# A change to a kernel

A Trainium2 kernel in raw Bass. Each change is traced through the code before it is run; then its result is given, and at the end why.

## The inputs

From the reference program:

~~~python
D_MODEL = 1024
BATCH = 1
SEQ = 512
DEPTH = 1
HEAD_DIM = 64
SB_HEADS = 8
DIL_GROUPS = ((128, 1), (512, 4), (2048, 16))
DIL_KV_HEADS = 4
DIL_Q_HEADS = DIL_KV_HEADS * len(DIL_GROUPS)
D_FF = 2816
ROPE_THETA = 10000.0
RMS_EPS = 1e-6
Q_BLOCK = 128
SB_W = SB_HEADS * HEAD_DIM
DQ_W = DIL_Q_HEADS * HEAD_DIM
DKV_W = DIL_KV_HEADS * HEAD_DIM
IN_SIZES = (SB_W, SB_W, SB_W, DQ_W, DKV_W, DKV_W, 2 * D_MODEL)
IN_WIDTH = SB_W * 3 + DQ_W + 2 * DKV_W + 2 * D_MODEL
kernel_name = "hybrid_stickbreak_dilated_macaron"
_drawn_inputs = setup_inputs
def setup_inputs(seed: int = 0) -> dict:
    key = jax.random.key(seed)
    ks = jax.random.split(key, 20)
    def w(k, shape, fan_in):
        return jax.random.normal(k, shape, jnp.float32) * fan_in ** -0.5
    def gain(k, shape):
        return 1.0 + 0.05 * jax.random.normal(k, shape, jnp.float32)
    L = DEPTH
    return {
        "x": jax.random.normal(ks[0], (BATCH, SEQ, D_MODEL), jnp.float32),
        "g_ffn1": gain(ks[1], (L, D_MODEL)),
        "w1_a": w(ks[2], (L, D_MODEL, D_FF), D_MODEL),
        "w3_a": w(ks[3], (L, D_MODEL, D_FF), D_MODEL),
        "w2_a": w(ks[4], (L, D_FF, D_MODEL), D_FF),
        "g_mix": gain(ks[5], (L, D_MODEL)),
        "w_in": w(ks[6], (L, D_MODEL, IN_WIDTH), D_MODEL),
        "b_gate": 0.01 * jax.random.normal(ks[7], (L, 2 * D_MODEL), jnp.float32),
        "w_sb_out": w(ks[8], (L, SB_W, D_MODEL), SB_W),
        "w_dil_out": w(ks[9], (L, DKV_W, D_MODEL), DKV_W),
        "w_o": w(ks[10], (L, D_MODEL, D_MODEL), D_MODEL),
        "g_ffn2": gain(ks[11], (L, D_MODEL)),
        "w1_b": w(ks[12], (L, D_MODEL, D_FF), D_MODEL),
        "w3_b": w(ks[13], (L, D_MODEL, D_FF), D_MODEL),
        "w2_b": w(ks[14], (L, D_FF, D_MODEL), D_FF),
        "g_final": gain(ks[15], (D_MODEL,)),
    }
def setup_inputs(seed=0):
    import zlib
    import numpy as np
    out = dict(_drawn_inputs(seed))
    spreads = {}
    factors = {'b_gate': 31.981, 'g_ffn2': 3.006}
    for name, (base, spread) in spreads.items():
        noise = np.random.default_rng([zlib.crc32(name.encode()), seed]).standard_normal(out[name].shape)
        drawn = base * np.exp(spread * noise) if base else spread * noise
        out[name] = __import__('jax').numpy.asarray(drawn.astype(out[name].dtype))
    for name, factor in factors.items():
        out[name] = (out[name] * factor).astype(out[name].dtype)
    return out
~~~

## The kernel

This version passes the check below. Parts that the changes do not touch are left out, as marked.

~~~python
from contextlib import ExitStack
import numpy as np
import concourse.bass as bass
from concourse import mybir
P = 128
SEQ = 512
D = 1024
KD = D // P
FF = 2816
NF = FF // P
CHUNKS = ((0, 8), (8, 8), (16, 6))
HD = 64
SB_PAIRS = 4
DL_PAIRS = 2
NG = 3
DIL = 4
BLK = SEQ // P
EPS = 1e-6
NEG = -1e30
RING = 4
FFN_UNITS = 3 * NF + 2
FFN_A = 0
MIX = 2 * NF + len(CHUNKS) * KD
MIX_UNITS = 3 * SB_PAIRS + (NG + 2) * DL_PAIRS
GATE = MIX + MIX_UNITS
END = GATE + KD
WO = END + 3 * KD
FFN_B = WO + KD
UNITS = FFN_B + 2 * NF + len(CHUNKS) * KD
DL_FILL = (2, 1, 2, 1, 2, 1, 2, 2, 1, 2, 1, 2, 1, 2, 1, 2)
END_COLS = ((0, 1024), (1024, 512), (1536, 256))
SB_BANKS = (((1, 0), (3, 384)), ((2, 0),), ((0, 0),))
SB_WIDTH = (512, 256, 512)
SB_AT = (0, 512, 768)
def chunk_base(base, c):
    return base + sum(2 * n + KD for _, n in CHUNKS[:c])
def unit_width(u):
    for base in (FFN_A, FFN_B):
        for c, (_, n) in enumerate(CHUNKS):
            at = chunk_base(base, c) + 2 * n
            if at <= u < at + KD:
                return n * P
    if END <= u < WO:
        return END_COLS[(u - END) % 3][1]
    return KD * P
def sb_block(i):
    for b, parts in enumerate(SB_BANKS):
        for blk, col in parts:
            if blk == i:
                return b, col
# ... lines 51 to 54 left out
    def fill(n):
        for _ in range(n):
            half, u = halves.pop(0)
            s.append((half, u))
            if half == "Ua" and MIX < u <= GATE:
                s.append(("fin", u - 1))
            if half == "Ub" and u >= GATE:
                held.append(u)
        if ("dpv", 1) in s:
            while held:
                s.append(("gate", held.pop(0)))
# ... lines 66 to 97 left out
MIX_STEPS = mix_schedule()
FINS = [w for kind, w in MIX_STEPS if kind == "fin"]
def mix_kind(u):
    n = u - MIX
    if n < 3 * SB_PAIRS:
        return ("q", "k", "v")[n % 3], n // 3, 0
    n -= 3 * SB_PAIRS
    g = n % (NG + 2)
    return ("rq" if g < NG else ("rk", "rv")[g - NG]), n // (NG + 2), min(g, NG - 1)
ROPES = [u for u in FINS if mix_kind(u)[0] in ("rq", "rk")]
TURNED = [u for u in FINS if mix_kind(u)[0] not in ("q", "k")]
def build(nc, A, out):
    F32, F32R, BF16 = mybir.dt.float32, mybir.dt.float32r, mybir.dt.bfloat16
    ALU, ACT, AX = mybir.AluOpType, mybir.ActivationFunctionType, mybir.AxisListType
    ctx = ExitStack()
    with ctx:
        def sb(name, shape, dt=F32, where=ctx):
            return where.enter_context(nc.sbuf_tensor(name, shape, dt))
        def sem(name):
            return ctx.enter_context(nc.semaphore(name))
        x = sb("x", [P, KD, SEQ])
        xg_hi = sb("xg_hi", [P, KD, SEQ], F32R)
        xg_lo = sb("xg_lo", [P, KD, SEQ], F32R)
        w_raw = sb("w_raw", [P, RING, KD * P])
        w_hi = sb("w_hi", [P, RING, KD * P], F32R)
        w_lo = sb("w_lo", [P, RING, KD * P], F32R)
        rstd = sb("rstd", [P, SEQ])
        gains = sb("gains", [P, 4, KD])
        bias = sb("bias", [P, 2, KD])
        hbias = sb("hbias", [P, 2, KD])
        ones = sb("ones", [P, P])
# ... lines 129 to 131 left out
        identf = sb("identf", [P, P])
# ... lines 133 to 136 left out
        mask_g0 = sb("mask_g0", [P, DIL, SEQ], BF16)
        mask_g12 = sb("mask_g12", [P, 2 * P], BF16)
        rope1 = sb("rope1", [P, SEQ])
        rope2 = sb("rope2", [P, SEQ])
        roped = sb("roped", [P, SEQ])
        stats = sb("stats", [P, 2, 4])
        mean = rope1
        with ExitStack() as ffn:
            ssum = sb("ssum", [P, SEQ], F32, ffn)
            sq = sb("sq", [P, 2, SEQ], F32, ffn)
            hid_hi = sb("hid_hi", [P, 8, SEQ], F32R, ffn)
            hid_lo = sb("hid_lo", [P, 8, SEQ], F32R, ffn)
            gate = sb("gate", [P, 2, SEQ], F32, ffn)
            act_gate = sb("act_gate", [P, 2, SEQ], F32, ffn)
# ... lines 151 to 170 left out
                def dl_buffers(jp, where):
                    dq_hi[jp] = sb(f"dq_hi{jp}", [P, NG, SEQ], F32R, where)
                    dq_lo[jp] = sb(f"dq_lo{jp}", [P, NG, SEQ], F32R, where)
                    dk_hi[jp] = sb(f"dk_hi{jp}", [P, SEQ], F32R, where)
                    dk_lo[jp] = sb(f"dk_lo{jp}", [P, SEQ], F32R, where)
                    dv_hi[jp] = sb(f"dv_hi{jp}", [P, DIL, P], F32R, where)
                    dv_lo[jp] = sb(f"dv_lo{jp}", [P, DIL, P], F32R, where)
# ... lines 178 to 192 left out
        acc = [ctx.enter_context(nc.psum_tensor(f"acc{i}", [P, SEQ], F32)) for i in range(RING)]
        pair_bank = ctx.enter_context(nc.psum_tensor("pair_bank", [P, 2 * SEQ], F32))
        bank = [pair_bank[:, 0:SEQ], pair_bank[:, SEQ:2 * SEQ]]
        bank += [ctx.enter_context(nc.psum_tensor(f"bank{i}", [P, SEQ], F32))[:] for i in (2, 3)]
        x_loaded = [sem(f"x_loaded{k}") for k in range(KD)]
        const_loaded = sem("const_loaded")
        w_loaded = [sem(f"w_loaded{i}") for i in range(RING)]
        whi_done = sem("whi_done")
        wlo_done = sem("wlo_done")
        unit_done = sem("unit_done")
        acc_read = [sem(f"acc_read{i}") for i in range(RING)]
        consts_made = sem("consts_made")
        sq_done = sem("sq_done")
        xg_hi_done = sem("xg_hi_done")
        xg_lo_done = sem("xg_lo_done")
        sum_done = sem("sum_done")
        gains_loaded = sem("gains_loaded")
        hbias_made = sem("hbias_made")
        sumsq_done = sem("sumsq_done")
        mean_done = sem("mean_done")
        rms_done = sem("rms_done")
        rstd_done = sem("rstd_done")
        silu_done = sem("silu_done")
        prod_done = sem("prod_done")
        hid_hi_done = sem("hid_hi_done")
        hid_lo_done = sem("hid_lo_done")
        raw_done = sem("raw_done")
        turned = sem("turned")
        rope_step = sem("rope_step")
# ... lines 222 to 245 left out
        merge_step = sem("merge_step")
        mg_hi_done = sem("mg_hi_done")
        mg_lo_done = sem("mg_lo_done")
        y_ready = sem("y_ready")
        out_stored = sem("out_stored")
        N_CONST = 10
        def reads(u0, i):
            n = len([u for u in range(u0 % RING, u0, RING) if not MIX <= u < GATE])
            return n + i
        block = ctx.enter_context(nc.Block())
        @block.sync
        def _(sp):
            def load(u0, i, src):
                s = u0 % RING
                if u0 >= RING:
                    sp.wait_ge(wlo_done, 4 * i + (u0 - RING + 1))
                sp.dma_start(w_raw[:, s, 0:src.shape[-1]], src).then_inc(w_loaded[s], 16)
            def ffn(base, w13, w2, first):
                for c, (f0, n) in enumerate(CHUNKS):
                    u = chunk_base(base, c)
                    i0 = 0
                    if first and c == 0:
                        i0 = 1
                    if i0 == 1:
                        u += RING
                    with sp.Fori(0, n // 2 - i0) as i:
                        for j in range(4):
                            load(u + j, i, w13[4 * i + (2 * f0 + 4 * i0 + j)])
                    u += 4 * (n // 2 - i0)
                    for m in range(KD):
                        load(u + m, 0, w2[m, :, f0 * P:(f0 + n) * P])
            sp.dma_start(gains[:], A["gains"]).then_inc(gains_loaded, 16)
            for k in range(KD):
                sp.dma_start(x[:, k, :], A["xT"][:, k, :]).then_inc(x_loaded[k], 16)
                if k < RING:
                    load(k, 0, A["w13a"][k])
            for t, name in ((bias, "bias"), (cos, "cos"), (sin, "sin"), (rot, "rot"), (identf, "identf"),
                            (trif, "trif"), (identb, "identb"), (mask_sb, "mask_sb"), (mask_g0, "mask_g0"),
                            (mask_g12, "mask_g12")):
                dst = t if name == "trif" else t[:]
                if name[0:4] == "mask" or name == "identb":
                    dst = dst.bitcast(mybir.dt.uint16)
                sp.dma_start(dst, A[name]).then_inc(const_loaded, 16)
            ffn(FFN_A, A["w13a"], A["w2a"], True)
            with sp.Fori(0, (MIX_UNITS - 2) // 4) as i:
                for j in range(4):
                    load(MIX + j, i, A["wmix"][4 * i + j])
            for u in range(GATE - 2, GATE):
                load(u, 0, A["wmix"][u - MIX])
            with sp.Fori(0, KD // 4) as i:
                for j in range(4):
                    load(GATE + j, i, A["wgate"][4 * i + j])
            with sp.Fori(0, KD // 4) as i:
                for j in range(12):
                    c, n = END_COLS[j % 3]
                    load(END + j, 3 * i, A["wend"][4 * i + j // 3, :, c:c + n])
            with sp.Fori(0, KD // 4) as i:
                for j in range(4):
                    load(WO + j, i, A["wo"][4 * i + j])
            ffn(FFN_B, A["w13b"], A["w2b"], False)
            for m in range(KD):
                sp.wait_ge(y_ready, m + 1)
                sp.dma_start(out[:, m, :], x[:, m, :]).then_inc(out_stored, 16)
            sp.wait_ge(out_stored, 16 * KD)
        @block.scalar
        def _(act):
            def split_hi(u0, i, width):
                s = u0 % RING
                act.wait_ge(w_loaded[s], 16 * i + 16 * (u0 // RING + 1))
                if u0 >= RING:
                    act.wait_ge(unit_done, 4 * i + (u0 - RING + 1))
                act.activation(w_hi[:, s, 0:width], w_raw[:, s, 0:width], ACT.Copy).then_inc(whi_done, 1)
            def square(m, n):
                if m >= 3:
                    act.wait_ge(sum_done, (KD - 1) * n + m - 2)
                dst = sq[:, m % 2, :] if m else ssum[:]
                act.activation(dst, x[:, m, :], ACT.Square).then_inc(sq_done, 1)
            def rms(n):
                act.wait_ge(mean_done, n + 1)
                act.activation(mean[:], mean[:], ACT.Sqrt).then_inc(rms_done, 1)
            def up_pair(base, fbase, c, i, tail, n_norm=None):
                for j in (0, 1):
                    u = base + 2 * j
                    for v in (u + 2, u + 3):
                        split_hi(v, i, unit_width(v) if tail else KD * P)
                    if n_norm is not None and j == 0:
                        rms(n_norm)
                    act.wait_ge(acc_read[u % RING], reads(u, i) + 1)
                    act.activation(act_gate[:, j, :], gate[:, j, :], ACT.Silu).then_inc(silu_done, 1)
                    act.wait_ge(prod_done, 2 * i + (fbase + j + 1))
                    act.activation(hid_hi[:, 2 * i + (j + c), :], prod[:, j, :], ACT.Copy).then_inc(hid_hi_done, 1)
            def ffn(base, fb, n_norm, n_next):
                for c, (f0, n) in enumerate(CHUNKS):
                    u = chunk_base(base, c)
                    lastpair = 1 if c == len(CHUNKS) - 1 else 0
                    lo = 1 if c == 0 else 0
                    if lo:
                        up_pair(u, fb + f0, 0, 0, True, n_norm)
                    with act.Fori(lo, n // 2 - lastpair) as i:
                        up_pair(u, fb + f0, 0, i, False)
                    if lastpair:
                        i = n // 2 - 1
                        up_pair(u + 4 * i, fb + f0 + 2 * i, 2 * i, 0, True)
                    u += 2 * n
                    for m in range(KD):
                        if u + m + 2 < UNITS:
                            split_hi(u + m + 2, 0, unit_width(u + m + 2))
                        if c == len(CHUNKS) - 1:
                            act.wait_ge(acc_read[(u + m) % RING], reads(u + m, 0) + 1)
                            square(m, n_next)
            split_hi(0, 0, KD * P)
            for k in range(KD):
                act.wait_ge(x_loaded[k], 16)
                square(k, 0)
                if k == 3:
                    split_hi(1, 0, KD * P)
            act.preload_act_table_set("silu_and_others")
            ffn(FFN_A, 0, 0, 1)
            for kind, w in MIX_STEPS:
                if kind == "Ua":
                    split_hi(w + 2, 0, unit_width(w + 2))
                elif kind == "norm":
                    rms(w)
# ... lines 369 to 374 left out
                elif kind == "fin":
# ... lines 376 to 398 left out
                    if what == "rq" and g == 0 and pair == 1:
                        act.wait_ge(pv_done, 2 * SB_PAIRS)
                    act.activation(dst, src, ACT.Copy).then_inc(op_hi_done, 1)
                elif kind == "scores":
                    for b in range(3):
# ... lines 404 to 406 left out
                        if w:
                            act.wait_ge(a_split, 3 * (w - 1) + b + 1)
                        act.activation(e, bank[b][:, 0:SB_WIDTH[b]], ACT.Abs).then_inc(soft_step, 1)
                        act.wait_ge(soft_step, 3 * t + 1)
                        act.activation(e, e, ACT.Exp, scale=-1.0).then_inc(soft_step, 1)
# ... lines 412 to 420 left out
                elif kind == "y":
                    rows = slice(HD * (w % 2), HD * (w % 2) + HD)
                    act.wait_ge(pv_done, w + 1)
                    act.activation(ys_hi[rows, w // 2, :], bank[3][rows, :], ACT.Copy).then_inc(ys_hi_done, 1)
                elif kind == "dscores":
                    n = DIL * w[0] + w[1]
# ... lines 427 to 434 left out
                elif kind == "dturn":
# ... lines 436 to 440 left out
                    act.activation(pT_hi[:, :, r * P:(r + 1) * P], bank[2].rearrange("p (b c) -> p b c", b=DIL),
                                   ACT.Copy).then_inc(pt_hi_done, 1)
                elif kind == "dy":
                    rows = slice(HD * (w % 2), HD * (w % 2) + HD)
                    act.wait_ge(dpv_done, w + 1)
                    act.activation(yd_hi[rows, w // 2, :].rearrange("c (p r) -> c r p", r=DIL),
                                   bank[3][rows, :].rearrange("c (r p) -> c r p", r=DIL),
                                   ACT.Copy).then_inc(yd_hi_done, 1)
            for i in range(KD // 4):
                for j in range(12):
# ... lines 451 to 456 left out
                                       bias=hbias[:, 1, m:m + 1]).then_inc(gate_done, 1)
                    if j % 3 == 2:
                        act.wait_ge(merge_step, m + 1)
                        act.activation(mg_hi[:, m, :], part[:, 0, :], ACT.Copy, scale=0.5).then_inc(mg_hi_done, 1)
            for m in range(KD):
                split_hi(WO + m + 2, 0, KD * P)
                act.wait_ge(acc_read[(WO + m) % RING], reads(WO + m, 0) + 1)
                square(m, 2)
            act.preload_act_table_set("silu_and_others")
            ffn(FFN_B, NF, 2, 3)
            rms(3)
        @block.vector
        def _(dve):
            def split_lo(u0, i, width):
                s = u0 % RING
                dve.wait_ge(whi_done, 4 * i + (u0 + 1))
                if u0 >= RING:
                    dve.wait_ge(unit_done, 4 * i + (u0 - RING + 1))
                dve.tensor_tensor(w_lo[:, s, 0:width], w_raw[:, s, 0:width], w_hi[:, s, 0:width].bitcast(F32),
                                  ALU.subtract).then_inc(wlo_done, 1)
            def prep(m, n):
                g = gains[:, n, m:m + 1]
                dve.tensor_scalar(xg_hi[:, m, :], x[:, m, :], g, None, ALU.mult).then_inc(xg_hi_done, 1)
                dve.wait_ge(xg_hi_done, KD * n + m + 1)
                dve.scalar_tensor_tensor(xg_lo[:, m, :], x[:, m, :], g, xg_hi[:, m, :].bitcast(F32),
                                         ALU.mult, ALU.subtract).then_inc(xg_lo_done, 1)
            def add_square(m, n):
                if m:
                    dve.wait_ge(sq_done, KD * n + m + 1)
                    if m > 1:
                        dve.wait_ge(sum_done, (KD - 1) * n + m - 1)
                    dve.tensor_tensor(ssum[:], ssum[:], sq[:, m % 2, :], ALU.add).then_inc(sum_done, 1)
            def norm(n):
                dve.wait_ge(sumsq_done, n + 1)
                dve.tensor_scalar(mean[:], bank[0], 1.0 / D, EPS, ALU.mult, ALU.add).then_inc(mean_done, 1)
                dve.wait_ge(rms_done, n + 1)
                dve.reciprocal(rstd[:], mean[:]).then_inc(rstd_done, 1)
                dve.wait_ge(rstd_done, n + 1)
            def up_pair(base, fbase, c, i, tail, n_norm=None):
                for j in (0, 1):
                    u = base + 2 * j
                    for v in (u + 2, u + 3):
                        split_lo(v, i, unit_width(v) if tail else KD * P)
                    if n_norm is not None and j == 0:
                        norm(n_norm)
                    for t, dst in ((0, gate), (1, up)):
                        s = (u + t) % RING
                        dve.wait_ge(unit_done, 4 * i + (u + t + 1))
                        dve.tensor_tensor(dst[:, j, :], acc[s][:], rstd[:], ALU.mult).then_inc(acc_read[s], 1)
                    dve.wait_ge(silu_done, 2 * i + (fbase + j + 1))
                    dve.wait_ge(acc_read[s], reads(u + 1, i) + 1)
                    dve.tensor_tensor(prod[:, j, :], act_gate[:, j, :], up[:, j, :], ALU.mult).then_inc(prod_done, 1)
                    dve.wait_ge(hid_hi_done, 2 * i + (fbase + j + 1))
                    dve.tensor_tensor(hid_lo[:, 2 * i + (j + c), :], prod[:, j, :],
                                      hid_hi[:, 2 * i + (j + c), :].bitcast(F32), ALU.subtract).then_inc(hid_lo_done, 1)
            def update_x(u, m, scale):
                s = u % RING
                dve.wait_ge(unit_done, u + 1)
                dve.scalar_tensor_tensor(x[:, m, :], acc[s][:], scale, x[:, m, :], ALU.mult,
                                         ALU.add).then_inc(acc_read[s], 1)
                return s, reads(u, 0)
            def ffn(base, fb, n_norm, n_next):
                for c, (f0, n) in enumerate(CHUNKS):
                    u = chunk_base(base, c)
                    lastpair = 1 if c == len(CHUNKS) - 1 else 0
                    lo = 1 if c == 0 else 0
                    if lo:
                        up_pair(u, fb + f0, 0, 0, True, n_norm)
                    with dve.Fori(lo, n // 2 - lastpair) as i:
                        up_pair(u, fb + f0, 0, i, False)
                    if lastpair:
                        i = n // 2 - 1
                        up_pair(u + 4 * i, fb + f0 + 2 * i, 2 * i, 0, True)
                    u += 2 * n
                    for m in range(KD):
                        if u + m + 2 < UNITS:
                            split_lo(u + m + 2, 0, unit_width(u + m + 2))
                        s, before = update_x(u + m, m, 0.5)
                        if c == len(CHUNKS) - 1:
                            if n_next < 3:
                                dve.wait_ge(acc_read[s], before + 1)
                                prep(m, n_next)
                            add_square(m, n_next)
            def take_out(w):
                what, pair, g = mix_kind(w)
                if w - 2 >= MIX:
                    dve.wait_ge(op_lo_done, w - 2 - MIX + 1)
                dve.wait_ge(unit_done, w + 1)
                if what == "q":
                    dve.scalar_tensor_tensor(raw[:, w % 2, :], acc[w % RING][:], HD ** -0.5, rstd[:], ALU.mult,
                                             ALU.mult).then_inc(raw_done, 1)
                elif what == "rv":
                    dve.tensor_tensor(raw[:, w % 2, :].rearrange("c (r p) -> c p r", r=DIL),
                                      acc[w % RING][:].rearrange("c (p r) -> c p r", r=DIL),
                                      rstd[:].rearrange("c (p r) -> c p r", r=DIL), ALU.mult).then_inc(raw_done, 1)
                else:
                    dve.tensor_tensor(raw[:, w % 2, :], acc[w % RING][:], rstd[:], ALU.mult).then_inc(raw_done, 1)
            dve.memset(ones[:], 1.0).then_inc(consts_made, 1)
            dve.wait_ge(gains_loaded, 16)
            split_lo(0, 0, KD * P)
            for k in range(KD):
                dve.wait_ge(x_loaded[k], 16)
                prep(k, 0)
                add_square(k, 0)
                if k == 3:
                    split_lo(1, 0, KD * P)
            dve.wait_ge(const_loaded, 16 * N_CONST)
            dve.tensor_scalar(hbias[:], bias[:], 0.5, None, ALU.mult).then_inc(hbias_made, 1)
            dve.memset(negones[:].bitcast(F32), -1.0).then_inc(consts_made, 1)
            dve.tensor_copy(tri[:], trif).then_inc(consts_made, 1)
            dve.wait_ge(consts_made, 3)
            ffn(FFN_A, 0, 0, 1)
            for kind, w in MIX_STEPS:
# ... lines 570 to 574 left out
                elif kind == "gate":
                    dve.wait_ge(unit_done, w + 1)
                    dve.wait_ge(dpv_done, 2)
                    dve.tensor_tensor(gsb[:, w - GATE, :], acc[w % RING][:], rstd[:],
                                      ALU.mult).then_inc(acc_read[w % RING], 1)
                elif kind == "Ub":
                    if MIX < w < GATE:
                        take_out(w)
                elif kind == "fin":
# ... lines 584 to 587 left out
                    if what in "qk":
                        hi, lo = (sq_hi, sq_lo) if what == "q" else (sk_hi, sk_lo)
                        dve.wait_ge(op_hi_done, fin)
                        dve.tensor_tensor(lo[:, pair % 2, :], src, hi[:, pair % 2, :].bitcast(F32),
                                          ALU.subtract).then_inc(op_lo_done, 1)
                    elif what in ("rq", "rk"):
                        t = 3 * ROPES.index(w)
                        if t:
                            dve.wait_ge(op_lo_done, n)
                        dve.wait_ge(raw_done, fin)
                        dve.tensor_tensor(rope1[:], src, cos[:], ALU.mult).then_inc(rope_step, 1)
                        dve.wait_ge(turned, TURNED.index(w) + 1)
                        dve.tensor_tensor(rope2[:], acc[w % RING][:], sin[:], ALU.mult).then_inc(rope_step, 1)
                        dve.wait_ge(rope_step, t + 2)
                        dve.tensor_tensor(roped[:].rearrange("c (r p) -> c p r", r=DIL),
                                          rope1[:].rearrange("c (p r) -> c p r", r=DIL),
                                          rope2[:].rearrange("c (p r) -> c p r", r=DIL),
                                          ALU.add).then_inc(rope_step, 1)
                        hi = dq_hi[pair][:, g, :] if what == "rq" else dk_hi[pair][:]
                        lo = dq_lo[pair][:, g, :] if what == "rq" else dk_lo[pair][:]
# ... lines 608 to 670 left out
                elif kind == "dlo":
# ... lines 672 to 676 left out
                    dve.tensor_tensor(pT_lo[:, :, r * P:(r + 1) * P], bank[2].rearrange("p (b c) -> p b c", b=DIL),
                                      pT_hi[:, :, r * P:(r + 1) * P].bitcast(F32), ALU.subtract).then_inc(pt_split, 1)
                elif kind == "dy":
                    rows = slice(HD * (w % 2), HD * (w % 2) + HD)
                    dve.wait_ge(yd_hi_done, w + 1)
                    natural = lambda t: t[rows, w // 2, :].rearrange("c (p r) -> c r p", r=DIL)
                    dve.tensor_tensor(natural(yd_lo), bank[3][rows, :].rearrange("c (r p) -> c r p", r=DIL),
                                      natural(yd_hi).bitcast(F32), ALU.subtract).then_inc(yd_done, 1)
            for i in range(KD // 4):
                for j in range(12):
# ... lines 687 to 689 left out
                    split_lo(v, 0, unit_width(v))
                    dve.wait_ge(unit_done, 12 * i + (u + 1))
                    if j % 3 == 0:
                        dve.tensor_tensor(gdl[:, j // 3 % 2, :], acc[s][:], rstd[:], ALU.mult).then_inc(acc_read[s], 1)
                    elif j % 3 == 1:
                        if m:
                            dve.wait_ge(mg_lo_done, m)
                        dve.scalar_tensor_tensor(part[:, 0, :], gsb[:, m, :], 1.0, acc[s][:], ALU.add,
                                                 ALU.mult).then_inc(acc_read[s], 1)
                    else:
                        dve.wait_ge(gate_done, m + (KD + 1))
                        dve.scalar_tensor_tensor(part[:, 1, :], gdl[:, j // 3 % 2, :], 1.0, acc[s][:], ALU.add,
                                                 ALU.mult).then_inc(acc_read[s], 1)
                        dve.wait_ge(acc_read[s], reads(u, 3 * i) + 1)
                        dve.wait_ge(acc_read[(u - 1) % RING], reads(u - 1, 3 * i) + 1)
                        dve.tensor_tensor(part[:, 0, :], part[:, 0, :], part[:, 1, :], ALU.add).then_inc(merge_step, 1)
                        dve.wait_ge(merge_step, m + 1)
                        dve.wait_ge(mg_hi_done, m + 1)
                        dve.scalar_tensor_tensor(mg_lo[:, m, :], part[:, 0, :], 0.5, mg_hi[:, m, :].bitcast(F32),
                                                 ALU.mult, ALU.subtract).then_inc(mg_lo_done, 1)
            for m in range(KD):
                split_lo(WO + m + 2, 0, KD * P)
                s, before = update_x(WO + m, m, 1.0)
                dve.wait_ge(acc_read[s], before + 1)
                prep(m, 2)
                add_square(m, 2)
            ffn(FFN_B, NF, 2, 3)
            norm(3)
            for m in range(KD):
                dve.scalar_tensor_tensor(x[:, m, :], x[:, m, :], gains[:, 3, m:m + 1], rstd[:], ALU.mult,
                                         ALU.mult).then_inc(y_ready, 1)
        @block.tensor
        def _(pe):
            def product(o, w_h, w_l, r_h, r_l, first, last, check=False):
                pe.matmul(o, w_h, r_h, start=first, stop=False, skip_group_check=check)
                pe.matmul(o, w_h, r_l, start=False, stop=False, skip_group_check=check)
                return pe.matmul(o, w_l, r_h, start=False, stop=last, skip_group_check=check)
            def bank_free(u0, i):
                last = u0 - RING
                if last < 0:
                    return
                if not MIX <= last < GATE:
                    pe.wait_ge(acc_read[u0 % RING], reads(u0, i))
                    return
                kind = mix_kind(last)[0]
                if kind in ("q", "k"):
                    pe.wait_ge(raw_done, last - MIX + 1)
                elif kind in ("rq", "rk"):
                    pe.wait_ge(rope_step, 3 * ROPES.index(last) + 2)
                else:
                    pe.wait_ge(op_lo_done, last - MIX + 1)
            def unit(u0, i, rhs, ks, before=None, half=None):
                s = u0 % RING
                n = len(ks)
                lo, hi = {None: (0, n), 0: (0, n // 2), 1: (n // 2, n)}[half]
                if half != 1:
                    pe.wait_ge(wlo_done, 4 * i + (u0 + 1))
                    bank_free(u0, i)
                for k in range(lo, hi):
                    if before:
                        before(k)
                    r_h, r_l = rhs(ks[k])
                    mm = product(acc[s][:], w_hi[:, s, k * P:(k + 1) * P], w_lo[:, s, k * P:(k + 1) * P], r_h, r_l,
                                 k == 0, k == n - 1)
                if half != 0:
                    mm.then_inc(unit_done, 1)
            xg = lambda k: (xg_hi[:, k, :], xg_lo[:, k, :])
            hid = lambda k: (hid_hi[:, k, :], hid_lo[:, k, :])
            K8 = list(range(KD))
            def norm(n):
                pe.wait_ge(sum_done, (KD - 1) * (n + 1))
                pe.matmul(bank[0], ones[:], ssum[:], start=True, stop=True).then_inc(sumsq_done, 1)
            def ffn(base, fb, n_norm):
                for c, (f0, n) in enumerate(CHUNKS):
                    u = chunk_base(base, c)
                    lo = 0
                    if c == 0:
                        lo = 1
                        unit(u, 0, xg, K8, lambda k: pe.wait_ge(xg_lo_done, KD * n_norm + k + 1))
                        norm(n_norm)
                        for j in (1, 2, 3):
                            unit(u + j, 0, xg, K8)
                    with pe.Fori(lo, n // 2) as i:
                        for j in range(4):
                            unit(u + j, i, xg, K8)
                    u += 2 * n
                    ks = list(range(n))
                    for m in range(4):
                        unit(u + m, 0, hid, ks, (lambda k: pe.wait_ge(hid_lo_done, fb + f0 + k + 1)) if m == 0 else None)
                    for m in range(4, 8):
                        unit(u + m, 0, hid, ks)
            pe.wait_ge(consts_made, 1)
            ffn(FFN_A, 0, 0)
            for kind, w in MIX_STEPS:
                if kind == "Ua":
                    unit(w, 0, xg, K8, (lambda k: pe.wait_ge(xg_lo_done, KD + k + 1)) if w == MIX else None, half=0)
                elif kind == "Ub":
                    unit(w, 0, xg, K8, (lambda k: pe.wait_ge(xg_lo_done, KD + k + 1)) if w == MIX else None, half=1)
                elif kind == "norm":
                    norm(w)
                elif kind == "fin":
# ... lines 791 to 794 left out
                    if what in ("rq", "rk"):
                        pe.matmul(acc[w % RING][:], rot[:], raw[:, w % 2, :], start=True, stop=True).then_inc(turned, 1)
                    else:
                        for b in range(BLK):
                            mm = pe.transpose(acc[w % RING][:, b * P:(b + 1) * P], raw[:, w % 2, b * P:(b + 1) * P],
                                              identf[:])
                        mm.then_inc(turned, 1)
                elif kind == "scores":
                    hp, a = w // 2, w % 2
                    rows = slice(HD * a, HD * a + HD)
                    pe.wait_ge(op_lo_done, 3 * hp + 2)
                    if w == 0:
                        pe.wait_ge(mean_done, 2)
                        pe.wait_ge(consts_made, 3)
                        pe.wait_ge(const_loaded, 16 * N_CONST)
# ... lines 810 to 847 left out
                elif kind == "dscores":
# ... lines 849 to 863 left out
                    pe.matmul(bank[1][:, 0:2 * P], identb[:], mask_g12[:], start=False, stop=True,
                              skip_group_check=True).then_inc(ds_done, 1)
                elif kind == "dturn":
                    j, r = w
# ... lines 868 to 871 left out
                    for b in range(DIL):
                        mm = pe.transpose(bank[2][:, b * P:(b + 1) * P], prob[:, n % 2, b * P:(b + 1) * P], identf[:])
                    mm.then_inc(pt_turned, 1)
                elif kind == "dpv":
                    jp = w // 2
# ... lines 877 to 882 left out
                    for b in range(DIL):
                        mm = product(bank[3], dv_hi[jp][:, b, :], dv_lo[jp][:, b, :],
                                     pT_hi[:, b, :], pT_lo[:, b, :], b == 0, b == DIL - 1)
                    mm.then_inc(dpv_done, 1)
            ys = lambda k: (ys_hi[:, k, :], ys_lo[:, k, :])
            yd = lambda k: (yd_hi[:, k, :], yd_lo[:, k, :])
# ... lines 889 to 894 left out
                    unit(END + j + 1, 3 * i, ys, K8[0:SB_PAIRS])
                    unit(END + j + 2, 3 * i, yd, K8[0:DL_PAIRS])
            for m in range(KD):
                unit(WO + m, 0, lambda k: (mg_hi[:, k, :], mg_lo[:, k, :]), K8,
                     (lambda k: pe.wait_ge(mg_lo_done, k + 1)) if m == 0 else None)
            ffn(FFN_B, NF, 2)
            norm(3)
def constants():
    half = HD // 2
    inv = (np.float32(10000.0) ** (-np.arange(half, dtype=np.float32) / np.float32(half))).astype(np.float32)
    ang = (np.arange(SEQ, dtype=np.float32)[:, None] * inv[None, :]).astype(np.float32).T
    row = np.arange(P) % half
    d = np.arange(P)
    rot = np.zeros((P, P), np.float32)
    low = d % HD < half
    rot[d[low] + half, d[low]] = -1.0
    rot[d[~low] - half, d[~low]] = 1.0
    i = np.arange(P)
    t = DIL * i[:, None, None, None] + np.arange(DIL)[None, :, None, None]
    s = DIL * i[None, None, None, :] + np.arange(DIL)[None, None, :, None]
    ok0 = (t - s >= 0) & (t - s <= P)
    back = i[:, None] - i[None, :]
    ok12 = np.concatenate([back >= 0, (back >= 0) & (back % 4 == 0)], 1)
    def bf16_bits(v):
        return (np.asarray(v, np.float32).view(np.uint32) >> 16).astype(np.uint16)
    return {
        "cos": np.cos(ang.astype(np.float64)).astype(np.float32)[row],
        "sin": np.sin(ang.astype(np.float64)).astype(np.float32)[row],
        "rot": rot,
        "identf": np.eye(P, dtype=np.float32),
        "trif": -(i[:, None] >= i[None, :]).astype(np.float32),
        "identb": bf16_bits(np.eye(P)),
        "mask_sb": bf16_bits(np.where(i[:, None] < i[None, :], 0.0, NEG)),
        "mask_g0": bf16_bits(np.where(ok0, 0.0, NEG)).reshape(P, DIL, SEQ),
        "mask_g12": bf16_bits(np.where(ok12, 0.0, NEG)),
    }
def kernel(**inputs):
# ... lines 932 to 934 left out
    def units(w):
        k, m = w.shape
        return w.reshape(k // P, P, m // P, P).transpose(2, 1, 0, 3).reshape(m // P, P, k)
    def pairs(w1, w3):
        return np.stack([units(w1), units(w3)], 1).reshape(2 * NF, P, D)
    win = units(a["w_in"][0])
    SBT, DQT = SB_PAIRS, NG * DL_PAIRS
# ... lines 942 to 950 left out
    cols = lambda v: v.reshape(-1, P).T
# ... lines 952 to 962 left out
    A = {n: nc.dram_tensor("in_" + n, v.shape, mybir.dt.from_np(v.dtype), kind="ExternalInput").ap()
         for n, v in arrays.items()}
    out = nc.dram_tensor("out", (P, KD, SEQ), mybir.dt.float32, kind="ExternalOutput").ap()
# ... lines 966 to 970 left out
~~~

## The check

Each version is built for the chip and then run in the instruction-level simulator with its race detector on. The run must end, and the outputs must be finite and agree with the reference within bounds. A version can fail by a data race, a semaphore race, a deadlock, NaN or inf, wrong values, a read of memory that it has not written, or a refusal by the build. The simulator fills memory that was never written with NaN and refuses most reads of bytes that still belong to an earlier tile.

## Change 1, to the kernel above

~~~diff
--- before.py
+++ after.py
@@ -28,6 +28,10 @@
 FFN_B = WO + KD
 UNITS = FFN_B + 2 * NF + len(CHUNKS) * KD
 DL_FILL = (2, 1, 2, 1, 2, 1, 2, 2, 1, 2, 1, 2, 1, 2, 1, 2)
+START_STEPS = ([("x", 0)] + [("w", (u, 0)) for u in range(RING)] + [("x", k) for k in range(1, KD // 2)]
+               + [("w", (0, 1)), ("sq", 0), ("sq", 1)] + [("x", k) for k in range(KD // 2, KD)]
+               + [("sq", 2), ("w", (1, 1)), ("sq", 3), ("sq", 4), ("w", (2, 1)), ("sq", 5), ("sq", 6),
+                  ("w", (3, 1)), ("sq", 7)])
 END_COLS = ((0, 1024), (1024, 512), (1536, 256))
 SB_BANKS = (((1, 0), (3, 384)), ((2, 0),), ((0, 0),))
 SB_WIDTH = (512, 256, 512)
@@ -140,7 +144,9 @@
         rope2 = sb("rope2", [P, SEQ])
         roped = sb("roped", [P, SEQ])
         stats = sb("stats", [P, 2, 4])
+        col = sb("col", [P, BLK])
         mean = rope1
+        diag = rope2
         with ExitStack() as ffn:
             ssum = sb("ssum", [P, SEQ], F32, ffn)
             sq = sb("sq", [P, 2, SEQ], F32, ffn)
@@ -197,6 +203,9 @@
         x_loaded = [sem(f"x_loaded{k}") for k in range(KD)]
         const_loaded = sem("const_loaded")
         w_loaded = [sem(f"w_loaded{i}") for i in range(RING)]
+        half_loaded = [sem(f"half_loaded{i}") for i in range(RING)]
+        half_hi_done = sem("half_hi_done")
+        half_lo_done = sem("half_lo_done")
         whi_done = sem("whi_done")
         wlo_done = sem("wlo_done")
         unit_done = sem("unit_done")
@@ -212,6 +221,8 @@
         mean_done = sem("mean_done")
         rms_done = sem("rms_done")
         rstd_done = sem("rstd_done")
+        diag_done = sem("diag_done")
+        spread_done = sem("spread_done")
         silu_done = sem("silu_done")
         prod_done = sem("prod_done")
         hid_hi_done = sem("hid_hi_done")
@@ -249,6 +260,8 @@
         y_ready = sem("y_ready")
         out_stored = sem("out_stored")
         N_CONST = 10
+        def half_cols(half):
+            return slice(half * KD * P // 2, (half + 1) * KD * P // 2)
         def reads(u0, i):
             n = len([u for u in range(u0 % RING, u0, RING) if not MIX <= u < GATE])
             return n + i
@@ -275,10 +288,12 @@
                     for m in range(KD):
                         load(u + m, 0, w2[m, :, f0 * P:(f0 + n) * P])
             sp.dma_start(gains[:], A["gains"]).then_inc(gains_loaded, 16)
-            for k in range(KD):
-                sp.dma_start(x[:, k, :], A["xT"][:, k, :]).then_inc(x_loaded[k], 16)
-                if k < RING:
-                    load(k, 0, A["w13a"][k])
+            for kind, w in START_STEPS:
+                if kind == "x":
+                    sp.dma_start(x[:, w, :], A["xT"][:, w, :]).then_inc(x_loaded[w], 16)
+                elif kind == "w":
+                    sp.dma_start(w_raw[:, w[0], half_cols(w[1])],
+                                 A["w13a"][w[0], :, half_cols(w[1])]).then_inc((w_loaded if w[1] else half_loaded)[w[0]], 16)
             for t, name in ((bias, "bias"), (cos, "cos"), (sin, "sin"), (rot, "rot"), (identf, "identf"),
                             (trif, "trif"), (identb, "identb"), (mask_sb, "mask_sb"), (mask_g0, "mask_g0"),
                             (mask_g12, "mask_g12")):
@@ -312,8 +327,7 @@
             def split_hi(u0, i, width):
                 s = u0 % RING
                 act.wait_ge(w_loaded[s], 16 * i + 16 * (u0 // RING + 1))
-                if u0 >= RING:
-                    act.wait_ge(unit_done, 4 * i + (u0 - RING + 1))
+                act.wait_ge(unit_done, 4 * i + (u0 - RING + 1))
                 act.activation(w_hi[:, s, 0:width], w_raw[:, s, 0:width], ACT.Copy).then_inc(whi_done, 1)
             def square(m, n):
                 if m >= 3:
@@ -327,9 +341,11 @@
                 for j in (0, 1):
                     u = base + 2 * j
                     for v in (u + 2, u + 3):
-                        split_hi(v, i, unit_width(v) if tail else KD * P)
+                        if n_norm != 0 or v >= RING:
+                            split_hi(v, i, unit_width(v) if tail else KD * P)
                     if n_norm is not None and j == 0:
                         rms(n_norm)
+                        act.preload_act_table_set("silu_and_others")
                     act.wait_ge(acc_read[u % RING], reads(u, i) + 1)
                     act.activation(act_gate[:, j, :], gate[:, j, :], ACT.Silu).then_inc(silu_done, 1)
                     act.wait_ge(prod_done, 2 * i + (fbase + j + 1))
@@ -351,15 +367,24 @@
                         if u + m + 2 < UNITS:
                             split_hi(u + m + 2, 0, unit_width(u + m + 2))
                         if c == len(CHUNKS) - 1:
+                            if m == 0:
+                                act.preload_act_table_set("sqrt_and_others")
                             act.wait_ge(acc_read[(u + m) % RING], reads(u + m, 0) + 1)
                             square(m, n_next)
-            split_hi(0, 0, KD * P)
-            for k in range(KD):
-                act.wait_ge(x_loaded[k], 16)
-                square(k, 0)
-                if k == 3:
-                    split_hi(1, 0, KD * P)
-            act.preload_act_table_set("silu_and_others")
+            act.preload_act_table_set("sqrt_and_others")
+            act.wait_ge(gains_loaded, 16)
+            for kind, w in START_STEPS:
+                if kind == "x":
+                    act.wait_ge(x_loaded[w], 16)
+                    act.activation(xg_hi[:, w, :], x[:, w, :], ACT.Copy,
+                                   scale=gains[:, 0, w:w + 1]).then_inc(xg_hi_done, 1)
+                elif kind == "sq":
+                    square(w, 0)
+                else:
+                    (u, half) = w
+                    act.wait_ge((w_loaded if half else half_loaded)[u], 16)
+                    act.activation(w_hi[:, u, half_cols(half)], w_raw[:, u, half_cols(half)],
+                                   ACT.Copy).then_inc(whi_done if half else half_hi_done, 1)
             ffn(FFN_A, 0, 0, 1)
             for kind, w in MIX_STEPS:
                 if kind == "Ua":
@@ -460,23 +485,25 @@
                         act.activation(mg_hi[:, m, :], part[:, 0, :], ACT.Copy, scale=0.5).then_inc(mg_hi_done, 1)
             for m in range(KD):
                 split_hi(WO + m + 2, 0, KD * P)
+                if m == 0:
+                    act.preload_act_table_set("sqrt_and_others")
                 act.wait_ge(acc_read[(WO + m) % RING], reads(WO + m, 0) + 1)
                 square(m, 2)
-            act.preload_act_table_set("silu_and_others")
             ffn(FFN_B, NF, 2, 3)
-            rms(3)
+            act.wait_ge(mean_done, 4)
+            act.activation(col[:], col[:], ACT.Sqrt).then_inc(rms_done, 1)
         @block.vector
         def _(dve):
             def split_lo(u0, i, width):
                 s = u0 % RING
                 dve.wait_ge(whi_done, 4 * i + (u0 + 1))
-                if u0 >= RING:
-                    dve.wait_ge(unit_done, 4 * i + (u0 - RING + 1))
+                dve.wait_ge(unit_done, 4 * i + (u0 - RING + 1))
                 dve.tensor_tensor(w_lo[:, s, 0:width], w_raw[:, s, 0:width], w_hi[:, s, 0:width].bitcast(F32),
                                   ALU.subtract).then_inc(wlo_done, 1)
             def prep(m, n):
                 g = gains[:, n, m:m + 1]
-                dve.tensor_scalar(xg_hi[:, m, :], x[:, m, :], g, None, ALU.mult).then_inc(xg_hi_done, 1)
+                if n:
+                    dve.tensor_scalar(xg_hi[:, m, :], x[:, m, :], g, None, ALU.mult).then_inc(xg_hi_done, 1)
                 dve.wait_ge(xg_hi_done, KD * n + m + 1)
                 dve.scalar_tensor_tensor(xg_lo[:, m, :], x[:, m, :], g, xg_hi[:, m, :].bitcast(F32),
                                          ALU.mult, ALU.subtract).then_inc(xg_lo_done, 1)
@@ -496,7 +523,8 @@
                 for j in (0, 1):
                     u = base + 2 * j
                     for v in (u + 2, u + 3):
-                        split_lo(v, i, unit_width(v) if tail else KD * P)
+                        if n_norm != 0 or v >= RING:
+                            split_lo(v, i, unit_width(v) if tail else KD * P)
                     if n_norm is not None and j == 0:
                         norm(n_norm)
                     for t, dst in ((0, gate), (1, up)):
@@ -536,7 +564,8 @@
                             if n_next < 3:
                                 dve.wait_ge(acc_read[s], before + 1)
                                 prep(m, n_next)
-                            add_square(m, n_next)
+                            if n_next < 3 or m < KD - 1:
+                                add_square(m, n_next)
             def take_out(w):
                 what, pair, g = mix_kind(w)
                 if w - 2 >= MIX:
@@ -553,13 +582,18 @@
                     dve.tensor_tensor(raw[:, w % 2, :], acc[w % RING][:], rstd[:], ALU.mult).then_inc(raw_done, 1)
             dve.memset(ones[:], 1.0).then_inc(consts_made, 1)
             dve.wait_ge(gains_loaded, 16)
-            split_lo(0, 0, KD * P)
-            for k in range(KD):
-                dve.wait_ge(x_loaded[k], 16)
-                prep(k, 0)
-                add_square(k, 0)
-                if k == 3:
-                    split_lo(1, 0, KD * P)
+            for kind, w in START_STEPS:
+                if kind == "x":
+                    dve.wait_ge(x_loaded[w], 16)
+                    prep(w, 0)
+                elif kind == "sq":
+                    add_square(w, 0)
+                else:
+                    (u, half) = w
+                    dve.wait_ge(whi_done if half else half_hi_done, u + 1)
+                    dve.tensor_tensor(w_lo[:, u, half_cols(half)], w_raw[:, u, half_cols(half)],
+                                      w_hi[:, u, half_cols(half)].bitcast(F32),
+                                      ALU.subtract).then_inc(wlo_done if half else half_lo_done, 1)
             dve.wait_ge(const_loaded, 16 * N_CONST)
             dve.tensor_scalar(hbias[:], bias[:], 0.5, None, ALU.mult).then_inc(hbias_made, 1)
             dve.memset(negones[:].bitcast(F32), -1.0).then_inc(consts_made, 1)
@@ -714,9 +748,17 @@
                 prep(m, 2)
                 add_square(m, 2)
             ffn(FFN_B, NF, 2, 3)
-            norm(3)
+            dve.wait_ge(sumsq_done, 4)
+            dve.tensor_scalar(col[:], bank[2][:, 0:BLK], 1.0 / D, EPS, ALU.mult, ALU.add).then_inc(mean_done, 1)
+            dve.wait_ge(rms_done, 4)
+            dve.reciprocal(col[:], col[:]).then_inc(rstd_done, 1)
+            dve.wait_ge(rstd_done, 4)
+            for b in range(BLK):
+                dve.tensor_scalar(diag[:, b * P:(b + 1) * P], identf[:], col[:, b:b + 1], None,
+                                  ALU.mult).then_inc(diag_done, 1)
+            dve.wait_ge(spread_done, 1)
             for m in range(KD):
-                dve.scalar_tensor_tensor(x[:, m, :], x[:, m, :], gains[:, 3, m:m + 1], rstd[:], ALU.mult,
+                dve.scalar_tensor_tensor(x[:, m, :], x[:, m, :], gains[:, 3, m:m + 1], bank[0], ALU.mult,
                                          ALU.mult).then_inc(y_ready, 1)
         @block.tensor
         def _(pe):
@@ -742,7 +784,7 @@
                 s = u0 % RING
                 n = len(ks)
                 lo, hi = {None: (0, n), 0: (0, n // 2), 1: (n // 2, n)}[half]
-                if half != 1:
+                if half != 1 or u0 < RING:
                     pe.wait_ge(wlo_done, 4 * i + (u0 + 1))
                     bank_free(u0, i)
                 for k in range(lo, hi):
@@ -765,10 +807,23 @@
                     lo = 0
                     if c == 0:
                         lo = 1
-                        unit(u, 0, xg, K8, lambda k: pe.wait_ge(xg_lo_done, KD * n_norm + k + 1))
-                        norm(n_norm)
-                        for j in (1, 2, 3):
-                            unit(u + j, 0, xg, K8)
+                        if n_norm:
+                            unit(u, 0, xg, K8, lambda k: pe.wait_ge(xg_lo_done, KD * n_norm + k + 1))
+                            norm(n_norm)
+                            for j in (1, 2, 3):
+                                unit(u + j, 0, xg, K8)
+                        else:
+                            for k in range(KD // 2):
+                                pe.wait_ge(xg_lo_done, k + 1)
+                                for j in range(RING):
+                                    if k == 0:
+                                        pe.wait_ge(half_lo_done, j + 1)
+                                    cols = slice(k * P, (k + 1) * P)
+                                    product(acc[j][:], w_hi[:, j, cols], w_lo[:, j, cols], *xg(k), k == 0, False)
+                            for j in range(RING):
+                                unit(u + j, 0, xg, K8, lambda k: pe.wait_ge(xg_lo_done, k + 1), half=1)
+                                if j == 1:
+                                    norm(n_norm)
                     with pe.Fori(lo, n // 2) as i:
                         for j in range(4):
                             unit(u + j, i, xg, K8)
@@ -898,7 +953,18 @@
                 unit(WO + m, 0, lambda k: (mg_hi[:, k, :], mg_lo[:, k, :]), K8,
                      (lambda k: pe.wait_ge(mg_lo_done, k + 1)) if m == 0 else None)
             ffn(FFN_B, NF, 2)
-            norm(3)
+            for part_sum, sm, count in ((ssum[:], sum_done, 3 * (KD - 1) + KD - 2), (sq[:, (KD - 1) % 2, :], sq_done, 4 * KD)):
+                pe.wait_ge(sm, count)
+                for b in range(BLK):
+                    last = sm is sq_done and b == BLK - 1
+                    mm = pe.matmul(bank[2][:, b:b + 1], part_sum[:, b * P:(b + 1) * P], ones[:, 0:1],
+                                   start=sm is sum_done and b == 0, stop=last, skip_group_check=True)
+            mm.then_inc(sumsq_done, 1)
+            for b in range(BLK):
+                pe.wait_ge(diag_done, b + 1)
+                mm = pe.matmul(bank[0][:, b * P:(b + 1) * P], ones[:], diag[:, b * P:(b + 1) * P], start=b == 0,
+                               stop=b == BLK - 1, skip_group_check=True)
+            mm.then_inc(spread_done, 1)
 def constants():
     half = HD // 2
     inv = (np.float32(10000.0) ** (-np.arange(half, dtype=np.float32) / np.float32(half))).astype(np.float32)
~~~

### Trace

1. The diff, in order.
   - `START_STEPS` is a new order of x loads, weight halves and squares.
   - New `col` [P,4], alias `diag = rope2`, and eight semaphores: four `half_loaded`, `half_hi_done`, `half_lo_done`, `diag_done`, `spread_done`. New helper `half_cols`.
   - SP start loads follow the list, with `w_raw` slots 0-3 in two 512-column halves.
   - `split_hi` and `split_lo` lose their `u0 >= RING` guard. `up_pair` skips v = 2, 3 when `n_norm` is 0.
   - Table preloads move. ACT writes `xg_hi` for norm 0.
   - DVE start follows the list, and the last `add_square` of norm 3 is dropped.
   - PE: units 0-3 run half by half.
   - The final norm goes through `bank[2]`, `col`, `diag`, `bank[0]`.

2. `START_STEPS` in full: x0, w(0..3,0), x1-x3, w(0,1), sq0, sq1, x4-x7, sq2, w(1,1), sq3, sq4, w(2,1), sq5, sq6, w(3,1), sq7. Every x, half and square occurs once. The half-1 loads raise `w_loaded[u]` to 16 and the half-0 loads raise `half_loaded[u]` to 16, so no wait can be met by the wrong half. The next load into slot 0 is unit 4. `split_hi(4, 0)` waits for `w_loaded[0]` at 32, which is 16 + 16.

3. Can ACT and DVE block each other at the start? `square(3)` waits `sum_done` >= 1, from `add_square(1)`, an earlier list entry; `square(5)` waits 3, from `add_square(3)`; `square(7)` waits 5. DVE waits only for ACT work of its own entry or earlier. Both walk one order and neither waits for PE here, so there is no cycle. `sq[:, 1]` is rewritten by `square(3)` after `add_square(1)`. The first writer of `ssum` is `square(0)`, and `add_square(1)` waits `sq_done` >= 2.

4. `xg_hi` for norm 0: ACT waits `gains_loaded` and `x_loaded[w]`, then writes and increments `xg_hi_done`. DVE `prep(w, 0)` waits w+1 before subtracting. Two engines now increment that semaphore. DVE's first increment is the ninth, after `prep(7, 0)` waited 8, so the values stay ordered. A per-partition scale pointer on ACTIVATE is an operand the Trainium skill's ScalarE page allows.

5. Slots 0-3 on PE. For k=0, j=0..3, PE waits `xg_lo_done` >= 1 and `half_lo_done` >= j+1; DVE had waited `half_hi_done` >= j+1 first, so columns 0-511 of `w_hi` and `w_lo` are written. k=1..3 read the same halves. The four open groups lie in four different `acc` banks, each with one `start`. Then `unit(j, ..., half=1)` has lo, hi = 4, 8, waits `wlo_done` >= j+1, `bank_free` returns as `last < 0`, and k=7 closes with `unit_done`. `norm(0)` after j=1 waits `sum_done` >= 7, which needs nothing from PE.

6. Does the SP load of unit 4 overwrite `w_raw[:, 0, 0:512]` under a reader? It waits `wlo_done` >= 1, the second-half subtract of slot 0. The first-half subtract comes earlier on DVE, and ACT's copy of that half is behind DVE's wait on `half_hi_done`. The Trainium skill (PSUM page) gives the VectorE queue as strict FIFO; both instructions are on it, and the earlier one's input is read before the later one finishes. The rewrite of `w_hi[:, 0]` waits `unit_done` >= 1. PE had waited `half_lo_done` >= 1 by then, so the DVE read of that half is covered.

7. The removed guard. Calls with u0 < RING remain only in the first chunk's `Fori`, v=2, 3. At i=1, v=2: `unit_done` >= 4-1 = 3; v=3: 4. In the last trip i=3: 11 and 12. In the preceding trip, j=1 already consumed units 4i-2 and 4i-1, so the waits are met. Trip 0 skips v=2, 3, done at the start with `whi_done` and `wlo_done` at 4, then handles 4 and 5; the DVE wait `whi_done` >= 5 matches. For norm 2, `n_norm != 0` keeps every split. In `unit`, `half != 1 or u0 < RING` leaves the mix units alone.

8. Tables: the new `sqrt_and_others` sits before squares and copies, which the Trainium skill's ScalarE page puts as cheap functions in every set. `Silu` has its own preload after each `rms`.

9. Final sums. `sum_done` gains 7 in norms 0-2 and 6 in norm 3, so 27 = 3*7 + 6. `sq_done` ends at 32. `ssum` holds m=0..6 and `sq[:, 1]` holds m=7; `square(7, 3)` waits 26, which is `add_square(5, 3)`, the last reader of that half. Nothing writes either afterwards.

10. Does `start` only at b=0 leave columns 1-3 stale? Each matmul has 128 output partitions, so the first clears the written bits of all four quadrants of `bank[2]`. Columns 1-3 then overwrite on the first round, and the second round adds on all four. The output [t, b] is the token's total. Old users of `bank[2]` belong to the mix; PE's `dpv` consumes `pT_lo`, made from it, though its exact waits are partly left out. Later PE work up to the final norm depends on DVE and ACT progress well past those reads.

11. The chain: `sumsq_done` 4 (three norms plus one), `mean_done` 4, ACT Sqrt on `col`, `rms_done` 4, reciprocal, `rstd_done` 4, all waited. `identf` was loaded before DVE passed `const_loaded`. `diag` block b is written before `diag_done` b+1. `ones` transposed times a diagonal gives rstd[t] on every partition. Starting at b=0 only again clears `bank[0]`, and the other three blocks overwrite disjoint columns. DVE had finished norm 2's read of `bank[0]` long before.

12. The dropped `add_square(7, 3)` also removed DVE's wait on `sq_done` 32, which had ordered its read of `x[:, 7]`. Is that order lost? DVE waits `sumsq_done` 4; PE waited `sq_done` 32; ACT waited for `acc_read` of that `update_x`. The order survives. The last products take x and gains from SBUF and only `bank[0]` from PSUM, so one PSUM tensor input. `y_ready` guards the stores.

13. Space grows by 16 bytes of data per partition for `col`; `rope2` is persistent and idle by FFN_B. The new semaphores add eight to a number well under the 256 on the core, of which some are reserved.

14. Weighing: no fault was found. The riskiest new access is PE's accumulation of four columns in `bank[2]`, closed by `start=sm is sum_done and b == 0` over full partitions with the 27 and 32 counts. Next is the half-slot reuse, closed by `wlo_done` on an in-order DVE. Left-out lines in the mix leave slight doubt. The forecast is a pass.

Verdict before the run: it passes the check (chance of passing: 87 in 100).

### Result

The version passed the check.

## Why change 1 passed

A near version failed with a semaphore race:

~~~text
SemaphoreRace: Activation (I-749) waits for semaphore $109 w_loaded0 >= 16, which can be met by SP (I-54) (incremented it to 16) and also by SP (I-61) (incremented it to 32): on hardware the wait may pass after either.
~~~

From that version to this one:

~~~diff
--- before.py
+++ after.py
@@ -204,4 +204,5 @@
         const_loaded = sem("const_loaded")
         w_loaded = [sem(f"w_loaded{i}") for i in range(RING)]
+        half_loaded = [sem(f"half_loaded{i}") for i in range(RING)]
         half_hi_done = sem("half_hi_done")
         half_lo_done = sem("half_lo_done")
@@ -293,5 +294,5 @@
                 elif kind == "w":
                     sp.dma_start(w_raw[:, w[0], half_cols(w[1])],
-                                 A["w13a"][w[0], :, half_cols(w[1])]).then_inc(w_loaded[w[0]], 16)
+                                 A["w13a"][w[0], :, half_cols(w[1])]).then_inc((w_loaded if w[1] else half_loaded)[w[0]], 16)
             for t, name in ((bias, "bias"), (cos, "cos"), (sin, "sin"), (rot, "rot"), (identf, "identf"),
                             (trif, "trif"), (identb, "identb"), (mask_sb, "mask_sb"), (mask_g0, "mask_g0"),
@@ -326,5 +327,5 @@
             def split_hi(u0, i, width):
                 s = u0 % RING
-                act.wait_ge(w_loaded[s], 16 * i + 16 * (u0 // RING + 2))
+                act.wait_ge(w_loaded[s], 16 * i + 16 * (u0 // RING + 1))
                 act.wait_ge(unit_done, 4 * i + (u0 - RING + 1))
                 act.activation(w_hi[:, s, 0:width], w_raw[:, s, 0:width], ACT.Copy).then_inc(whi_done, 1)
@@ -382,5 +383,5 @@
                 else:
                     (u, half) = w
-                    act.wait_ge(w_loaded[u], 16 * (half + 1))
+                    act.wait_ge((w_loaded if half else half_loaded)[u], 16)
                     act.activation(w_hi[:, u, half_cols(half)], w_raw[:, u, half_cols(half)],
                                    ACT.Copy).then_inc(whi_done if half else half_hi_done, 1)
~~~

The easiest place to break is the start, where each ring slot is filled by two DMAs and ACT is to copy half 0 without waiting for half 1. This version gives each half its own semaphore: the load increments `(w_loaded if w[1] else half_loaded)[w[0]]`, and ACT waits for 16 on the same choice, so only one DMA can meet either wait.

In the near version both halves raised `w_loaded[u]`. Its message says that Activation's wait for `w_loaded0 >= 16` can be met by SP I-54 (to 16) or I-61 (to 32). The two loads of slot 0 stand seven places apart in `START_STEPS`, matching 54 and 61. Nothing made I-61 wait for I-54 or for ACT's wait, so the half-0 copy could start on the other half's completion. The Trainium skill's DMA page gives the rule: two DMAs in flight must not share a semaphore when a wait counts only the first of them, because the later one's engines can fill the count.

With half 0 moved away, `w_loaded[0]` reaches 16 from half 1 alone. The next increment, unit 4's load, waits for `wlo_done >= 1`; that follows DVE's wait on `whi_done`, and so ACT's wait for 16. `split_hi` accordingly expects `u0 // RING + 1` loads, 32 for unit 4, where the near version needed one more.

On a chip. No chip run of this version is shown, and a pass in the simulator leaves that open.

The trace in hindsight. The forecast was right. Step 2 decided it: the halves raise different semaphores, and unit 4's wait at 32 recounts as 16 + 16. Step 6 supplies the ordering before that next load.

Step 8 is false in "`Silu` has its own preload after each `rms`": the change adds one such preload, in `up_pair`, reached with `n_norm` 0 and 2; the mix's `rms(w)` gets none from it. The same step credits the ScalarE page with squares in every set; the page names relu, copy, identity and abs there.

Step 9's 27, 32 and 26 recount correctly, as do step 7's 3, 4, 11 and 12. Step 10's earlier readers of `bank[2]` rested on partly left-out lines, and step 13's semaphore total was not counted; the pass settles both for the check only.

To carry over. When one load is split into two DMAs so that its first part can be used early, check that each part has its own semaphore unless the second DMA is issued only after the first's count was waited for. Then recount every later wait on the semaphore that remains.
